# A change to a kernel

A Trainium2 kernel in Tile for eight cores. Each change is traced through the code before it is run; then its result is given, and at the end why.

## The inputs

From the reference program:

~~~python
D_MODEL = 1024
BATCH = 1
SEQ = 256
DEPTH = 1
ATTN_HEADS = 8
ATTN_HEAD_DIM = 64
ATTN_WIDTH = ATTN_HEADS * ATTN_HEAD_DIM
MOBA_BLOCK = 256
MOBA_TOPK = 3
MOBA_Q_BLOCK = 64
REL_BUCKETS = 32
REL_MAX_DISTANCE = 128
DN_HEADS = 4
DN_HEAD_K = 128
DN_HEAD_V = 128
DN_QK_WIDTH = DN_HEADS * DN_HEAD_K
DN_V_WIDTH = DN_HEADS * DN_HEAD_V
DN_CONV_WIDTH = 4
DN_CONV_CH = 2 * DN_QK_WIDTH + DN_V_WIDTH
DN_CHUNK = 64
D_MIX = ATTN_WIDTH + DN_V_WIDTH
IN_COLS = 4 * ATTN_WIDTH + DN_CONV_CH + DN_V_WIDTH + 2 * DN_HEADS
EPS = 1e-6
kernel_name = "hymba_moba_gated_deltanet_layer"
_drawn_inputs = setup_float32
def setup_float32(seed: int = 0) -> dict:
    key = jax.random.key(0)
    ks = jax.random.split(key, 12)
    f32 = jnp.float32
    x = jax.random.normal(ks[0], (BATCH, SEQ, D_MODEL), f32)
    rel_bias = 0.5 * jax.random.normal(ks[1], (REL_BUCKETS, ATTN_HEADS), f32)
    norm_w = 1.0 + 0.02 * jax.random.normal(ks[2], (DEPTH, D_MODEL), f32)
    w_in = jax.random.normal(ks[3], (DEPTH, D_MODEL, IN_COLS), f32) * D_MODEL ** -0.5
    q_norm_w = 1.0 + 0.02 * jax.random.normal(ks[4], (DEPTH, ATTN_HEAD_DIM), f32)
    k_norm_w = 1.0 + 0.02 * jax.random.normal(ks[5], (DEPTH, ATTN_HEAD_DIM), f32)
    conv_w = jax.random.normal(ks[6], (DEPTH, DN_CONV_WIDTH, DN_CONV_CH), f32) * DN_CONV_WIDTH ** -0.5
    a_log = jnp.log(jax.random.uniform(ks[7], (DEPTH, DN_HEADS), f32, minval=1.0, maxval=16.0))
    dt = jnp.exp(jax.random.uniform(ks[8], (DEPTH, DN_HEADS), f32,
                                    minval=math.log(1e-3), maxval=math.log(1e-1)))
    dt_bias = dt + jnp.log(-jnp.expm1(-dt))
    dn_norm_w = 1.0 + 0.02 * jax.random.normal(ks[9], (DEPTH, DN_HEAD_V), f32)
    w_out = jax.random.normal(ks[10], (DEPTH, D_MIX, D_MODEL), f32) * D_MIX ** -0.5
    return {"x": x, "rel_bias": rel_bias, "norm_w": norm_w, "w_in": w_in,
            "q_norm_w": q_norm_w, "k_norm_w": k_norm_w, "conv_w": conv_w,
            "a_log": a_log, "dt_bias": dt_bias, "dn_norm_w": dn_norm_w, "w_out": w_out}
def setup_float32(seed=0):
    import zlib
    import numpy as np
    out = dict(_drawn_inputs(seed))
    spreads = {}
    factors = {'norm_w': 4.033, 'q_norm_w': 8.0, 'k_norm_w': 8.0, 'dn_norm_w': 19.623, 'rel_bias': 5.633}
    for name, (base, spread) in spreads.items():
        noise = np.random.default_rng([zlib.crc32(name.encode()), seed]).standard_normal(out[name].shape)
        drawn = base * np.exp(spread * noise) if base else spread * noise
        out[name] = __import__('jax').numpy.asarray(drawn.astype(out[name].dtype))
    for name, factor in factors.items():
        out[name] = (out[name] * factor).astype(out[name].dtype)
    return out
def setup_inputs():
    return {k: jnp.asarray(v).astype(jnp.bfloat16) for k, v in setup_float32(0).items()}
~~~

## The kernel

This version passes the check below. Lines that stand in the diff are not repeated here, as marked.

~~~python
import math
from contextlib import ExitStack
import ml_dtypes
import numpy as np
from concourse import bass, mybir
AF = mybir.ActivationFunctionType
ALU = mybir.AluOpType
BF = mybir.dt.bfloat16
F32 = mybir.dt.float32
def input_shard_spec():
    return {}
def _bucket_onehot():
    u = np.arange(384)
    n = np.maximum(255 - u, 0)
    nf = np.maximum(n, 1).astype(np.float32)
    large = 16 + (np.log(nf / np.float32(16)) / np.float32(math.log(8.0)) * np.float32(16)).astype(np.int32)
    b = np.where(n < 16, n, np.minimum(large, 31))
    oh = np.zeros((33, 384), np.float32)
    for c in range(384):
        oh[b[c] if c <= 255 else 32, c] = 1.0
    return oh
def kernel(tc, ins, outs):
    nc = tc.nc
    x, w_in, w_out = ins["x"], ins["w_in"], ins["w_out"]
    out = outs[0]
    ET = mybir.EngineType
    r = np.arange(128)
    jj, ii = r[:, None], r[None, :]
    same = (jj // 16) == (ii // 16)
    masks = -np.concatenate([(ii > jj) & same, (ii > jj) & ~same], axis=1).astype(np.float32)
    mk_d = nc.inline_tensor(masks.astype(ml_dtypes.bfloat16), "mk_const")
    oh_d = nc.inline_tensor(_bucket_onehot().astype(ml_dtypes.bfloat16), "oh_const")
    with ExitStack() as es:
        pool = es.enter_context(tc.sbuf_pool(name="sb", bufs=1))
        pp = es.enter_context(tc.psum_pool(name="ps", bufs=7))
        dp = es.enter_context(tc.tile_pool(name="dr", bufs=1, space=bass.MemoryType.DRAM))
        es.enter_context(tc.manual_schedule(engines={ET.PE, ET.DVE, ET.Activation, ET.Pool, ET.SP}))
        def sb(shape, dt, name):
            return pool.tile(shape, dt, name=name)
        def ps(name, dt=F32):
            return pp.tile([128, 512 if dt == F32 else 1024], dt, name=name, tag="bank")
        x_sb = sb([128, 2, 1024], BF, "x_sb")
        xv = x[0].rearrange("(t p) d -> p t d", p=128)
        wv = w_in[0].rearrange("(k p) c -> p k c", p=128)
        nc.sync.dma_start(out=x_sb[:, 0], in_=xv[:, 0])
        nw = sb([8, 128], BF, "nw")
# ... lines 47 to 56 stand in the diff
        nc.gpsimd.memset(ones[:], 1.0)
        ident = sb([128, 128], BF, "ident")
        nc.gpsimd.affine_select(
            out=ident[:], in_=ones[:], pattern=[[-1, 128]], compare_op=ALU.is_equal, fill=0.0, base=0, channel_multiplier=1
        )
        ident = ident[:]
        dps = pp.tile([128, 512], F32, name="dps", tag="dps", bufs=1)
        def warm(n, cols=512):
            for _ in range(n):
                nc.tensor.matmul(dps[:, 0:cols], dum[:, 0:128], dum[:, 0:cols], start=True, stop=True)
        warm(4)
        pid = nc.partition_id()
        h = pid % 4
        base = (pid // 4) * 2048 + h * 128
        w_sb = sb([128, 4, 8, 128], BF, "w_sb")
        def load_w(eng, j):
            eng.dma_start(out=w_sb[:, j], in_=wv[:, :, bass.ds(base + 512 * j, 128)])
        load_w(nc.scalar, 1)
        nc.scalar.preload_act_table(AF.Tanh)
        ones32 = sb([128, 128], F32, "ones32")
        nc.gpsimd.memset(ones32[:], 1.0)
        ident32 = sb([128, 128], F32, "ident32")
        nc.gpsimd.tensor_copy(ident32[:], ident)
        mhalf = sb([128, 8], F32, "mhalf")
        nc.gpsimd.memset(mhalf[:], -0.5)
        half = sb([128, 2], F32, "half")
        nc.gpsimd.memset(half[:], 0.5)
        relb = sb([33, 2], BF, "relb")
        nc.gpsimd.memset(relb[:], -1e30)
        vps = ps("vps", BF)
        nc.tensor.transpose(vps[:, 0:8], nw[:], ident[0:8, 0:8])
        cols = sb([128, 8], F32, "cols")
        nc.vector.tensor_copy(cols[:], vps[:, 0:8])
        ssx = [sb([128, 1], F32, f"ssx{t}") for t in range(2)]
        hT = sb([128, 8, 256], BF, "hT")
        rx = sb([128, 2], F32, "rx")
# ... lines 93 to 120 stand in the diff
        with tc.If(pid >= 4) as cmp:
            _deltanet(nc, tc, sb, ps, locals())
        with cmp.Else():
            _attention(nc, tc, sb, ps, dp, locals())
        nc.sync.dma_start(
            out=wo[:], in_=w_out[0].rearrange("(k p) c -> p k c", p=128)[:, :, bass.ds(pid * 128, 128)]
        )
        nc.sync.dma_start(out=xres[:], in_=xv[:, :, bass.ds(pid * 128, 128)])
        yg = [sb([128, 8, 128], BF, f"yg{t}") for t in range(2)]
        fin = [sb([128, 8, 128], BF, f"fin{t}") for t in range(2)]
        osl = [sb([128, 128], BF, f"osl{t}") for t in range(2)]
        shared = [t_[:] for t_ in yg + fin]
        with tc.collective(replica_groups=[list(range(8))], shared_outs=shared, sems=4) as cc:
            s = cc.sems
            for t in range(2):
                inc = cc.remote_dma_broadcast_einops(yg[t][:], yT[t][:], remote_sem=s[t], repeat="R p f -> S p R f")
            for t in range(2):
                cc.wait_inc(s[t], inc, acquire=[yg[t][:]])
                op = ps("op")
                for k in range(8):
                    nc.tensor.matmul(op[:, 0:128], yg[t][:, k], wo[:, k], start=(k == 0), stop=(k == 7))
                nc.vector.tensor_tensor(osl[t][:], op[:, 0:128], xres[:, t], ALU.add)
                cc.remote_dma_broadcast_einops(fin[t][:], osl[t][:], remote_sem=s[2 + t], repeat="R p f -> S p R f")
            for t in range(2):
                cc.wait_inc(s[2 + t], inc, acquire=[fin[t][:]])
                (nc.sync if t == 0 else nc.scalar).dma_start(
# ... lines 147 to 279 stand in the diff
    m16, moff = mk[:, 0], mk[:, 1]
    load_w(nc.sync, 0)
    load_w(nc.sync, 3)
    def mm(o, l, r_, start=True, stop=True):
        nc.tensor.matmul(o, l, r_, start=start, stop=stop)
    def evac(dst, src, b):
        if b == 0:
            nc.vector.tensor_copy(dst, src)
        else:
            nc.scalar.copy(dst, src)
    raws, cvs, s2 = {}, {}, {}
    def proj_mm(j, k):
        if k == 0:
            raws[j] = ps(f"rp{j}")
        mm(raws[j][:, 0:256], w_sb[:, j, k], hT[:, k], k == 0, k == 7)
    def conv_mm(j, t):
        if t == 0:
            cvs[j] = ps(f"cv{j}")
        mm(cvs[j][:, 0:256], diag[:, t * 3 + j], pads[j][:, t : t + 256], t == 0, t == 3)
    def tanh(j):
        th = sb([128, 256], F32, f"th{j}")
        nc.scalar.activation(th[:], cvs[j][:, 0:256], AF.Tanh, scale=0.5)
        return th
# ... lines 303 to 308 stand in the diff
            if queue:
                queue.pop(0)()
            else:
                warm(1, 256)
    def drain():
        while queue:
            queue.pop(0)()
    pads = {}
    for j in (1, 2, 0):
        pads[j] = sb([128, 260], BF, f"pad{j}")
# ... lines 319 to 394 stand in the diff
    for t in range(4):
        conv_mm(2, t)
    for t in range(4):
        nc.scalar.activation(diag[:, t * 3], ident, AF.Copy, scale=cc[:, t * 3 : t * 3 + 1])
    thv = tanh(2)
    for k in range(8):
        proj_mm(0, k)
    E0 = sb([128, 2, 128], F32, "E0")
    E1 = sb([128, 128], F32, "E1")
    nc.vector.tensor_tensor_scan(
        E0[:].rearrange("p a b -> p (a b)"),
        ab_p[:, 0:256],
        btd[:, 0:2].rearrange("p a b -> p (a b)"),
        0.0,
        ALU.mult,
        ALU.add,
    )
    Es = (E0[:, 0], E1[:], E0[:, 1])
    E16 = sb([128, 2, 128], F32, "E16")
    Eof = sb([128, 2, 128], F32, "Eof")
    nc.gpsimd.tensor_tensor(E16[:, 0], Es[0], m16, ALU.mult)
    sske = sb([128, 2], F32, "sske")
    nc.vector.tensor_scalar(sske[:], ssk[:, 0:2], 4e-6, None, ALU.add)
    nc.vector.tensor_tensor_scan(E1[:], ab_p[:, 128:256], btd[:, 2], 0.0, ALU.mult, ALU.add)
# ... lines 419 to 428 stand in the diff
    B = [sb([128, 128], BF, f"B{b}") for b in range(2)]
    C10 = sb([128, 128], BF, "C10")
# ... lines 431 to 440 stand in the diff
            p = ps(name + "p")
            n = 0
            if which in ("both", "n"):
                mm(p[:, n : n + 128], XT[b], X[b])
                n += 128
            if which in ("both", "t"):
                mm(p[:, n : n + 128], X[b], XT[b])
                n += 128
            s = sb([128, n], BF, f"{name}{b}")
            evac(s[:], p[:, 0:n], b)
            res.append(s)
        if which == "both":
            return [s[:, 0:128] for s in res], [s[:, 128:256] for s in res]
        return [s[:] for s in res]
    def grow(L, terms, name, b_eng=(0, 1)):
        res = []
        for b in range(2):
            p = ps(name + "p")
            n = len(terms[b])
            for i, t_ in enumerate(terms[b]):
                mm(p[:, 0:128], ident, t_, i == 0, False)
            for i, t_ in enumerate(terms[b]):
                mm(p[:, 0:128], L[b], t_, False, i == n - 1)
            s = sb([128, 128], BF, f"{name}{b}")
            evac(s[:], p[:, 0:128], b_eng[b])
# ... lines 466 to 498 stand in the diff
        nc.tensor.transpose(vt[:, t * 128 : t * 128 + 128], v2[:, t * 128 : t * 128 + 128], ident)
    fill(2)
    Nl, NTl = [], []
    for b in range(2):
        p = ps("np")
        mm(p[:, 0:128], YT[b], B[b][:])
        mm(p[:, 128:256], B[b][:], YT[b])
        s = sb([128, 256], BF, f"n{b}")
# ... lines 507 to 523 stand in the diff
    sqq = sb([128, 256], BF, "sqq")
# ... lines 525 to 564 stand in the diff
        oa, ob = ps(f"oa{t}"), ps(f"ob{t}")
        for o in (oa, ob):
# ... lines 567 to 573 stand in the diff
        os_ = sb([128, 128], BF, f"os{t}")
        nc.vector.tensor_copy(os_[:], ob[:, 0:128])
        lg = sb([128, 1], F32, f"lg{t}")
        nc.vector.tensor_scalar(lg[:], ms[t][:], 1.0 / 128, e2[:, t : t + 1], ALU.mult, ALU.add)
        rt = sb([128, 1], F32, f"rt{t}")
        nc.gpsimd.tensor_tensor(rt[:], lg[:], mhalf[:, 0:1], ALU.pow)
        rts.append((os_, rt))
        fill(3)
    for t, (os_, rt) in enumerate(rts):
        dg = sb([128, 128], BF, f"rdg{t}")
        nc.vector.tensor_scalar(dg[:], ident, rt[:], None, ALU.mult)
# ... lines 585 to 590 stand in the diff
~~~

## The check

Each version is built for the chip and then run in the instruction-level simulator with its race detector on. The run must end, and the outputs must be finite and agree with the reference within bounds. A version can fail by a data race, a semaphore race, a deadlock, NaN or inf, wrong values, a read of memory that it has not written, or a refusal by the build. The simulator fills memory that was never written with NaN and refuses most reads of bytes that still belong to an earlier tile. Tile gives a tile its slot at its first write; tiles of one tag take their slots in the order in which the code first writes them, while other ready work may be reordered; a deadlock over slots is found when the kernel is built. The race detector takes semaphore waits and drains, with what follows from them, as order. Queue order serves between TensorE's matmuls and transposes, except in the row-tile case below; on another engine it does not order a compute instruction's write after an earlier compute instruction's read, whatever the distance. It also counts as data races, when nothing orders them, two engines on one PSUM bank and 32-partition quadrant, reads included; two matmuls from different row tiles of one tiling mode into one bank and quadrant; and two Pool instructions in which different Q7 cores both read or both write the same 16 partitions, the cores being counted from each operand's start partition. A wait on an engine's compute instruction covers its earlier compute instructions. Most reads of SBUF or PSUM bytes last written under another tensor's name are refused, padding included.

## Change 1, to the kernel above

~~~diff
--- before.py
+++ after.py
@@ -47,10 +47,7 @@
         nc.sync.dma_start(out=nw[:], in_=ins["norm_w"][0].rearrange("(k p) -> k p", p=128))
         nc.sync.dma_start(out=x_sb[:, 1], in_=xv[:, 1])
         wba = sb([128, 8, 8], BF, "wba")
-        nc.sync.dma_start(out=wba[:], in_=wv[:, :, 4096:4104])
         ab = sb([1, 8], BF, "ab")
-        nc.sync.dma_start(out=ab[:, 0:4], in_=ins["a_log"][0:1, :])
-        nc.sync.dma_start(out=ab[:, 4:8], in_=ins["dt_bias"][0:1, :])
         dum = sb([128, 512], BF, "dum")
         nc.vector.memset(dum[:], 0.0)
         ones = sb([128, 128], BF, "ones")
@@ -93,28 +90,34 @@
         rxd = sb([128, 2, 128], F32, "rxd")
         rbc = sb([128, 256], F32, "rbc")
         for t in range(2):
-            tp = ps("tp", BF)
-            for k in range(8):
-                nc.tensor.transpose(tp[:, k * 128 : k * 128 + 128], x_sb[:, t, k * 128 : k * 128 + 128], ident)
-            warm(4, 256)
+            for g in range(2):
+                tp = ps("tp", BF)
+                for k in range(4):
+                    kk = g * 4 + k
+                    nc.tensor.transpose(tp[:, k * 128 : k * 128 + 128], x_sb[:, t, kk * 128 : kk * 128 + 128], ident)
+                nc.vector.tensor_tensor(
+                    hT[:, g * 4 : g * 4 + 4, t * 128 : t * 128 + 128],
+                    tp[:, 0:512].rearrange("p (a b) -> p a b", a=4),
+                    cols[:, g * 4 : g * 4 + 4].unsqueeze(2).to_broadcast([128, 4, 128]),
+                    ALU.mult,
+                )
             junk = sb([128, 1024], BF, f"junk{t}")
             nc.scalar.activation(junk[:], x_sb[:, t], AF.Square, accum_out=ssx[t][:])
             msx = sb([128, 1], F32, f"msx{t}")
             nc.gpsimd.tensor_scalar(msx[:], ssx[t][:], 1.0 / 1024, 1e-6, ALU.mult, ALU.add)
             nc.gpsimd.tensor_tensor(rx[:, t : t + 1], msx[:], mhalf[:, 0:1], ALU.pow)
-            nc.vector.tensor_tensor(
-                hT[:, :, t * 128 : t * 128 + 128],
-                tp[:].rearrange("p (a b) -> p a b", a=8),
-                cols[:].unsqueeze(2).to_broadcast([128, 8, 128]),
-                ALU.mult,
-            )
-        for t in range(2):
-            nc.vector.tensor_scalar(rxd[:, t], ident32[:], rx[:, t : t + 1], None, ALU.mult)
+        warm(3, 256)
+        def diag_r():
+            for t in range(2):
+                nc.vector.tensor_scalar(rxd[:, t], ident32[:], rx[:, t : t + 1], None, ALU.mult)
         def bcast_r():
             rbp = ps("rbp")
             for t in range(2):
                 nc.tensor.matmul(rbp[:, t * 128 : t * 128 + 128], ones32[:], rxd[:, t], start=True, stop=True)
-            nc.scalar.copy(rbc[:], rbp[:, 0:256])
+            rbps.append(rbp)
+        rbps = []
+        def rbc_copy():
+            nc.scalar.copy(rbc[:], rbps[-1][:, 0:256])
         yT = [sb([128, 128], BF, f"yT{t}") for t in range(2)]
         wo = sb([128, 8, 128], BF, "wo")
         xres = sb([128, 2, 128], BF, "xres")
@@ -147,133 +150,196 @@
                     out=out[0, t * 128 : t * 128 + 128, :], in_=fin[t][:].rearrange("p r c -> p (r c)")
                 )
 def _attention(nc, tc, sb, ps, dp, c):
-    w_sb, hT, rx, ident, yT, bcast_r, h, ins, oh_d, load_w = (
-        c[n] for n in ("w_sb", "hT", "rx", "ident", "yT", "bcast_r", "h", "ins", "oh_d", "load_w")
+    w_sb, hT, rx, ident, yT, bcast_r, diag_r, h, ins, oh_d, load_w, mhalf, relb, rbc, warm = (
+        c[n]
+        for n in (
+            "w_sb", "hT", "rx", "ident", "yT", "bcast_r", "diag_r", "h", "ins", "oh_d", "load_w", "mhalf", "relb",
+            "rbc", "warm",
+        )
     )
-    mhalf = c["mhalf"]
     load_w(nc.sync, 0)
-    load_w(nc.sync, 2)
-    relb = c["relb"]
     nc.sync.dma_start(out=relb[0:32, :], in_=ins["rel_bias"][:, bass.ds(h * 2, 2)])
     oh = sb([33, 384], BF, "oh")
     nc.sync.dma_start(out=oh[:], in_=oh_d[:, :])
+    load_w(nc.sync, 2)
     qkn = sb([2, 128], BF, "qkn")
-    for hh in range(2):
-        nc.sync.dma_start(out=qkn[0:1, hh * 64 : hh * 64 + 64], in_=ins["q_norm_w"][0:1, :])
-        nc.sync.dma_start(out=qkn[1:2, hh * 64 : hh * 64 + 64], in_=ins["k_norm_w"][0:1, :])
+    for i, n in enumerate(("q_norm_w", "k_norm_w")):
+        nc.sync.dma_start(
+            out=qkn[i : i + 1, :].rearrange("a (b d) -> a b d", b=2),
+            in_=ins[n][0:1, :].unsqueeze(1).to_broadcast([1, 2, 64]),
+        )
     load_w(nc.sync, 3)
-    bias = sb([128, 2, 256], BF, "bias")
+    qk = [sb([128, 256], BF, f"qk{t}") for t in range(2)]
+    v = [sb([128, 128], BF, f"v{t}") for t in range(2)]
+    sq = [sb([128, 256], F32, f"sq{t}") for t in range(2)]
+    ss = sb([128, 2, 4], F32, "ss")
+    ms = sb([128, 2, 4], F32, "ams")
+    rs = sb([128, 2, 4], F32, "ars")
+    rb = [sb([33, 128], BF, f"rb{hd}") for hd in range(2)]
     for hd in range(2):
-        rb = sb([33, 128], BF, f"rb{hd}")
-        nc.gpsimd.tensor_copy(rb[:], relb[:, hd : hd + 1].to_broadcast([33, 128]))
-        gp = ps("gp")
-        nc.tensor.matmul(gp[:, 0:384], rb[:], oh[:], start=True, stop=True)
-        gs = sb([128, 384], BF, f"gs{hd}")
-        nc.scalar.copy(gs[:], gp[:, 0:384])
-        scr = dp.tile([128 * 384], BF, name=f"scr{hd}")
-        nc.sync.dma_start(out=scr[:].rearrange("(p u) -> p u", u=384), in_=gs[:])
-        skew = scr[127 : 127 + 128 * 383].rearrange("(p u) -> p u", u=383)[:, 0:256]
-        nc.sync.dma_start(out=bias[:, hd], in_=skew)
-    qkv = sb([128, 2, 384], BF, "qkv")
-    sq = sb([128, 2, 256], F32, "sq")
-    ss = sb([128, 8], F32, "ss")
+        nc.gpsimd.tensor_copy(rb[hd][:], relb[:, hd : hd + 1].to_broadcast([33, 128]))
+    diag_r()
+    qkps = []
     for t in range(2):
         qp = ps("qp")
+        qkps.append(qp)
         for k in range(8):
             nc.tensor.matmul(
-                qp[:, 0:384].rearrange("p (j c) -> p j c", j=3),
+                qp[:, 0:256].rearrange("p (j c) -> p j c", j=2),
                 hT[:, k, t * 128 : t * 128 + 128],
-                w_sb[:, 0:3, k],
+                w_sb[:, 0:2, k],
                 start=(k == 0),
                 stop=(k == 7),
             )
-        nc.vector.tensor_scalar(qkv[:, t], qp[:, 0:384], rx[:, t : t + 1], None, ALU.mult)
-        nc.scalar.activation(sq[:, t], qkv[:, t, 0:256], AF.Square)
+    gps = []
+    for hd in range(2):
+        gp = ps("gp")
+        gps.append(gp)
+        nc.tensor.matmul(gp[:, 0:384], rb[hd][:], oh[:], start=True, stop=True)
+    for t in range(2):
+        nc.vector.tensor_scalar(qk[t][:], qkps[t][:, 0:256], rx[:, t : t + 1], None, ALU.mult)
+        nc.scalar.activation(sq[t][:], qk[t][:], AF.Square)
+    bias = [sb([128, 256], BF, f"bias{hd}") for hd in range(2)]
+    scrs = []
+    for hd in range(2):
+        gs = sb([128, 384], BF, f"gs{hd}")
+        nc.scalar.copy(gs[:], gps[hd][:, 0:384])
+        scr = dp.tile([128 * 384], BF, name=f"scr{hd}")
+        scrs.append(scr)
+        nc.sync.dma_start(out=scr[:].rearrange("(p u) -> p u", u=384), in_=gs[:])
+    for hd in range(2):
+        skew = scrs[hd][127 : 127 + 128 * 383].rearrange("(p u) -> p u", u=383)[:, 0:256]
+        nc.sync.dma_start(out=bias[hd][:], in_=skew)
+    for t in range(2):
         nc.vector.tensor_reduce(
-            ss[:, t * 4 : t * 4 + 4], sq[:, t].rearrange("p (a b) -> p a b", b=64), mybir.AxisListType.X, ALU.add
-        )
-    ms = sb([128, 8], F32, "ams")
-    nc.vector.tensor_scalar(ms[:], ss[:], 1.0 / 64, 1e-6, ALU.mult, ALU.add)
-    rs = sb([128, 8], F32, "ars")
-    nc.gpsimd.tensor_tensor(rs[:], ms[:], mhalf[:], ALU.pow)
+            ss[:, t], sq[t][:].rearrange("p (a b) -> p a b", b=64), mybir.AxisListType.X, ALU.add
+        )
+        nc.vector.tensor_scalar(ms[:, t], ss[:, t], 1.0 / 64, 1e-6, ALU.mult, ALU.add)
+        nc.gpsimd.tensor_tensor(rs[:, t], ms[:, t], mhalf[:, 0:4], ALU.pow)
+    bcast_r()
+    c["rbc_copy"]()
+    vp = [ps("vp0"), ps("vp1")]
+    for t in range(2):
+        for k in range(8):
+            nc.tensor.matmul(
+                vp[t][:, 0:128], hT[:, k, t * 128 : t * 128 + 128], w_sb[:, 2, k], start=(k == 0), stop=(k == 7)
+            )
+        nc.scalar.activation(v[t][:], vp[t][:, 0:128], AF.Copy, scale=rx[:, t : t + 1])
     qps = ps("qps", BF)
     nc.tensor.transpose(qps[:, 0:2], qkn[:], ident[0:2, 0:2])
     qkc = sb([128, 2], F32, "qkc")
     nc.vector.tensor_copy(qkc[:], qps[:, 0:2])
     wqk = sb([128, 1], F32, "wqk")
     nc.vector.tensor_scalar(wqk[:], qkc[:, 0:1], qkc[:, 1:2], 0.125, ALU.mult, ALU.mult)
-    qn = sb([128, 2, 256], BF, "qn")
-    qT = sb([128, 256], BF, "qT")
-    kT = sb([128, 256], BF, "kT")
-    tq = ps("tq", BF)
-    for t in range(2):
-        nc.vector.tensor_tensor(
-            qn[:, t].rearrange("p (a b) -> p a b", b=64),
-            qkv[:, t, 0:256].rearrange("p (a b) -> p a b", b=64),
-            rs[:, t * 4 : t * 4 + 4].unsqueeze(2).to_broadcast([128, 4, 64]),
-            ALU.mult,
-        )
-        nc.tensor.transpose(tq[:, t * 128 : t * 128 + 128], qn[:, t, 0:128], ident)
-        nc.tensor.transpose(tq[:, 256 + t * 128 : 256 + t * 128 + 128], qn[:, t, 128:256], ident)
-    nc.vector.tensor_scalar(qT[:], tq[:, 0:256], wqk[:], None, ALU.mult)
-    nc.scalar.copy(kT[:], tq[:, 256:512])
     zp = ps("azp")
     for k in range(8):
         nc.tensor.matmul(zp[:, 0:256], w_sb[:, 3, k], hT[:, k], start=(k == 0), stop=(k == 7))
-    bcast_r()
-    rbc = c["rbc"]
+    qT = sb([128, 256], BF, "qT")
+    kT = sb([128, 256], BF, "kT")
+    tq, tk = ps("tq", BF), ps("tk", BF)
+    for t in range(2):
+        ts = slice(t * 128, t * 128 + 128)
+        qn = sb([128, 256], BF, f"qn{t}")
+        nc.vector.tensor_tensor(
+            qn[:].rearrange("p (a b) -> p a b", b=64),
+            qk[t][:].rearrange("p (a b) -> p a b", b=64),
+            rs[:, t].unsqueeze(2).to_broadcast([128, 4, 64]),
+            ALU.mult,
+        )
+        nc.tensor.transpose(tq[:, ts], qn[:, 0:128], ident)
+        nc.tensor.transpose(tk[:, ts], qn[:, 128:256], ident)
+        warm(3, 256)
+    nc.vector.tensor_scalar(qT[:], tq[:, 0:256], wqk[:], None, ALU.mult)
+    nc.scalar.copy(kT[:], tk[:, 0:256])
     zr = sb([128, 256], F32, "zr")
     nc.vector.tensor_tensor(zr[:], zp[:, 0:256], rbc[:], ALU.mult)
     th = sb([128, 256], F32, "zth")
     nc.scalar.activation(th[:], zr[:], AF.Tanh, scale=0.5)
+    units = [(t, hd) for t in range(2) for hd in range(2)]
+    nm = [sb([128, 1], F32, f"nm{u}") for u in range(4)]
+    ls = [sb([128, 1], F32, f"ls{u}") for u in range(4)]
+    rl = [sb([128, 1], F32, f"rl{u}") for u in range(4)]
+    pt = [sb([128, 256], BF, f"p{u}") for u in range(4)]
+    dg = [sb([128, 128], BF, f"dg{u}") for u in range(4)]
+    pT = [sb([128, 256], BF, f"pT{u}") for u in range(4)]
+    sps = []
+    for t, hd in units:
+        hs = slice(hd * 64, hd * 64 + 64)
+        n = 128 * (t + 1)
+        sp = ps("sp")
+        sps.append(sp)
+        nc.tensor.matmul(sp[:, 0:n], ident, bias[hd][:, 256 - n : 256], start=True, stop=False)
+        nc.tensor.matmul(sp[:, 0:n], qT[hs, t * 128 : t * 128 + 128], kT[hs, 0:n], start=False, stop=True)
+    def s_max(u):
+        n = 128 * (units[u][0] + 1)
+        nc.vector.tensor_reduce(nm[u][:], sps[u][:, 0:n], mybir.AxisListType.X, ALU.max, negate=True)
+        nc.scalar.activation(pt[u][:, 0:n], sps[u][:, 0:n], AF.Exp, bias=nm[u][:], accum_out=ls[u][:])
+    ot = {}
     sz = sb([128, 256], F32, "sz")
+    def s_out(u):
+        t, hd = units[u]
+        n = 128 * (t + 1)
+        hs = slice(hd * 64, hd * 64 + 64)
+        nc.vector.reciprocal(rl[u][:], ls[u][:])
+        nc.vector.tensor_scalar(dg[u][:], ident, rl[u][:], None, ALU.mult)
+        ptp = ps("ptp")
+        for jt in range(t + 1):
+            js = slice(jt * 128, jt * 128 + 128)
+            nc.tensor.matmul(ptp[:, js], pt[u][:, js], dg[u][:], start=True, stop=True)
+        warm(3, 256)
+        if u % 2 == 0:
+            nc.vector.tensor_copy(pT[u][:, 0:n], ptp[:, 0:n])
+        else:
+            nc.scalar.copy(pT[u][:, 0:n], ptp[:, 0:n])
+    def s_val(u):
+        t, hd = units[u]
+        hs = slice(hd * 64, hd * 64 + 64)
+        if hd == 0:
+            ot[t] = ps("ot")
+        for jt in range(t + 1):
+            nc.tensor.matmul(
+                ot[t][hs, 0:128],
+                v[jt][:, hd * 64 : hd * 64 + 64],
+                pT[u][:, jt * 128 : jt * 128 + 128],
+                start=(jt == 0),
+                stop=(jt == t),
+            )
+        if hd == 1:
+            nc.vector.scalar_tensor_tensor(
+                yT[t][:], ot[t][:, 0:128], 0.5, sz[:, t * 128 : t * 128 + 128], ALU.mult, ALU.mult
+            )
+    s_max(0)
+    s_max(1)
     nc.vector.scalar_tensor_tensor(sz[:], th[:], 1.0, zr[:], ALU.add, ALU.mult)
-    nm = sb([128, 4], F32, "nm")
-    ls = sb([128, 4], F32, "ls")
-    rl = sb([128, 4], F32, "rl")
-    for hd in range(2):
-        hs = slice(hd * 64, hd * 64 + 64)
-        ptp = ps("ptp")
-        for t in range(2):
-            u = hd * 2 + t
-            n = 128 * (t + 1)
-            sp = ps("sp")
-            nc.tensor.matmul(sp[:, 0:n], qT[hs, t * 128 : t * 128 + 128], kT[hs, 0:n], start=True, stop=False)
-            nc.tensor.matmul(sp[:, 0:n], ident, bias[:, hd, 256 - n : 256], start=False, stop=True)
-            nc.vector.tensor_reduce(nm[:, u : u + 1], sp[:, 0:n], mybir.AxisListType.X, ALU.max, negate=True)
-            pt = sb([128, 256], BF, f"p{u}")
-            nc.scalar.activation(pt[:, 0:n], sp[:, 0:n], AF.Exp, bias=nm[:, u : u + 1], accum_out=ls[:, u : u + 1])
-            nc.vector.reciprocal(rl[:, u : u + 1], ls[:, u : u + 1])
-            dg = sb([128, 128], BF, f"dg{u}")
-            nc.vector.tensor_scalar(dg[:], ident, rl[:, u : u + 1], None, ALU.mult)
-            for jt in range(t + 1):
-                o = t * 128 if jt == 0 else 256
-                nc.tensor.matmul(ptp[:, o : o + 128], pt[:, jt * 128 : jt * 128 + 128], dg[:], start=True, stop=True)
-        pT = sb([128, 384], BF, f"pT{hd}")
-        nc.vector.tensor_copy(pT[:], ptp[:, 0:384])
-        ot = ps("ot")
-        nc.tensor.matmul(ot[hs, 0:256], qkv[:, 0, 256 + hd * 64 : 320 + hd * 64], pT[:, 0:256], start=True, stop=False)
-        nc.tensor.matmul(
-            ot[hs, 128:256], qkv[:, 1, 256 + hd * 64 : 320 + hd * 64], pT[:, 256:384], start=False, stop=True
-        )
-        for t in range(2):
-            cs = slice(t * 128, t * 128 + 128)
-            nc.vector.scalar_tensor_tensor(yT[t][hs, :], ot[hs, cs], 0.5, sz[hs, cs], ALU.mult, ALU.mult)
+    s_max(2)
+    s_out(0)
+    s_max(3)
+    s_out(1)
+    s_val(0)
+    s_out(2)
+    s_val(1)
+    s_out(3)
+    s_val(2)
+    s_val(3)
 def _deltanet(nc, tc, sb, ps, c):
-    w_sb, wba, hT, rx, ident, ident32, ones, ones32, ab, yT, bcast_r, h, ins, mk_d, load_w, rbc, warm, mhalf, half = (
+    w_sb, wba, hT, rx, ident, ident32, ones, ones32, ab, yT, bcast_r, h, ins, mk_d, load_w, rbc, warm, mhalf, half, diag_r, rbc_copy = (
         c[n]
         for n in (
             "w_sb", "wba", "hT", "rx", "ident", "ident32", "ones", "ones32", "ab", "yT", "bcast_r", "h", "ins",
-            "mk_d", "load_w", "rbc", "warm", "mhalf", "half",
+            "mk_d", "load_w", "rbc", "warm", "mhalf", "half", "diag_r", "rbc_copy",
         )
     )
     blocks = ((0, 0), (1, 1), (0, 1))
+    wv = c["wv"]
+    nc.sync.dma_start(out=wba[:], in_=wv[:, :, 4096:4104])
     vec = sb([13, 128], BF, "vec")
     nc.sync.dma_start(
         out=vec[0:12, :],
         in_=ins["conv_w"][0].rearrange("t (g c) -> (t g) c", c=512)[:, bass.ds(h * 128, 128)],
     )
     nc.sync.dma_start(out=vec[12:13, :], in_=ins["dn_norm_w"][0:1, :])
+    nc.sync.dma_start(out=ab[:, 0:4], in_=ins["a_log"][0:1, :])
+    nc.sync.dma_start(out=ab[:, 4:8], in_=ins["dt_bias"][0:1, :])
     load_w(nc.sync, 2)
     mk = sb([128, 2, 128], BF, "mk")
     nc.sync.dma_start(out=mk[:].rearrange("p a b -> p (a b)"), in_=mk_d[:, :])
@@ -303,6 +369,10 @@
     def silu(j, th):
         s2[j] = sb([128, 256], BF, f"s2{j}")
         nc.vector.scalar_tensor_tensor(s2[j][:], th[:], 1.0, cvs[j][:, 0:256], ALU.add, ALU.mult)
+    def pad_pool(j):
+        rs_ = sb([128, 256], F32, f"raw{j}")
+        nc.scalar.copy(rs_[:], raws[j][:, 0:256])
+        nc.gpsimd.tensor_tensor(pads[j][:, 3:259], rs_[:], rbc[:], ALU.mult)
     queue = []
     def fill(n):
         for _ in range(n):
@@ -319,76 +389,87 @@
         nc.gpsimd.memset(pads[j][:, 0:4], 0.0)
     btd = sb([128, 3, 128], F32, "btd")
     nc.gpsimd.memset(btd[:, 1], 0.0)
+    vps2 = ps("vps2", BF)
+    nc.tensor.transpose(vps2[:, 0:13], vec[:], ident[0:13, 0:13])
+    bap = ps("bap")
+    for t in range(2):
+        for k in range(8):
+            mm(bap[:, t * 8 : t * 8 + 8], hT[:, k, t * 128 : t * 128 + 128], wba[:, k], k == 0, k == 7)
     abp = ps("abp")
     mm(abp[:, 0:8], ones[0:1, :], ab[:])
+    for k in range(4):
+        proj_mm(1, k)
+    bcast_r()
+    for k in range(4, 8):
+        proj_mm(1, k)
+    cc = sb([128, 16], F32, "cc")
+    nc.vector.tensor_copy(cc[:, 0:13], vps2[:, 0:13])
+    diag = sb([128, 12, 128], BF, "diag")
+    def tap_dve(i):
+        nc.vector.tensor_scalar(diag[:, i], ident, cc[:, i : i + 1], None, ALU.mult)
+    tap_dve(1)
+    diag_r()
     par = sb([128, 2], F32, "par")
     nc.vector.tensor_copy(par[:], abp[:, bass.ds(h, 2, 4)])
     aneg = sb([128, 1], F32, "aneg")
     nc.scalar.activation(aneg[:], par[:, 0:1], AF.Exp)
-    bap = ps("bap")
-    for t in range(2):
-        for k in range(8):
-            mm(bap[:, t * 8 : t * 8 + 8], hT[:, k, t * 128 : t * 128 + 128], wba[:, k], k == 0, k == 7)
-    bcast_r()
-    for k in range(8):
-        proj_mm(1, k)
-    vps2 = ps("vps2", BF)
-    nc.tensor.transpose(vps2[:, 0:13], vec[:], ident[0:13, 0:13])
-    ba = sb([128, 2, 2], F32, "ba")
-    nc.vector.tensor_tensor(
-        ba[:],
-        bap[:, 0:16].rearrange("p (t c) -> p t c", t=2)[:, :, bass.ds(h, 2, 4)],
-        rx[:].unsqueeze(2).to_broadcast([128, 2, 2]),
-        ALU.mult,
-    )
-    nc.vector.tensor_scalar(aneg[:], aneg[:], -1.0, None, ALU.mult)
     ua = sb([128, 2], F32, "ua")
-    nc.vector.tensor_scalar(ua[:], ba[:, :, 1], par[:, 1:2], None, ALU.add)
-    cc = sb([128, 16], F32, "cc")
+    bb = sb([128, 2], F32, "bb")
+    for t in range(2):
+        nc.vector.tensor_scalar(
+            ua[:, t : t + 1], bap[:, bass.ds(h + (t * 8 + 4), 1)], rx[:, t : t + 1], par[:, 1:2], ALU.mult, ALU.add
+        )
+    for t in range(2):
+        nc.vector.tensor_scalar(
+            bb[:, t : t + 1], bap[:, bass.ds(h + t * 8, 1)], rx[:, t : t + 1], None, ALU.mult
+        )
     nab = sb([128, 2], F32, "nab")
     nc.vector.scalar_tensor_tensor(nab[:], ua[:], -1.0, ua[:], ALU.mult, ALU.min)
+    nc.vector.tensor_scalar(aneg[:], aneg[:], -1.0, None, ALU.mult)
+    tap_dve(4)
     amx = sb([128, 2], F32, "amx")
     nc.vector.tensor_scalar(amx[:], ua[:], 0.0, aneg[:], ALU.max, ALU.mult)
-    nc.vector.tensor_copy(cc[:, 0:13], vps2[:, 0:13])
+    tap_dve(7)
+    tap_dve(10)
     en = sb([128, 2], F32, "en")
     nc.scalar.activation(en[:], nab[:], AF.Exp)
     em = sb([128, 2], F32, "em")
     nc.scalar.activation(em[:], amx[:], AF.Exp)
     thb = sb([128, 2], F32, "thb")
-    nc.scalar.activation(thb[:], ba[:, :, 0], AF.Tanh, scale=0.5)
+    nc.scalar.activation(thb[:], bb[:], AF.Tanh, scale=0.5)
     nc.gpsimd.tensor_scalar(en[:], en[:], 1.0, None, ALU.add)
     al = sb([128, 2], F32, "al")
     nc.gpsimd.tensor_tensor(al[:], en[:], aneg[:].to_broadcast([128, 2]), ALU.pow)
     nc.gpsimd.tensor_tensor(al[:], al[:], em[:], ALU.mult)
-    diag = sb([128, 12, 128], BF, "diag")
-    for t in range(4):
-        nc.vector.tensor_scalar(diag[:, t * 3 + 1], ident, cc[:, t * 3 + 1 : t * 3 + 2], None, ALU.mult)
+    rbc_copy()
     nc.vector.tensor_tensor(pads[1][:, 3:259], raws[1][:, 0:256], rbc[:], ALU.mult)
     for t in range(4):
         nc.scalar.activation(diag[:, t * 3 + 2], ident, AF.Copy, scale=cc[:, t * 3 + 2 : t * 3 + 3])
+    for k in range(4):
+        proj_mm(2, k)
     for t in range(4):
         conv_mm(1, t)
     th = tanh(1)
-    for k in range(8):
+    for k in range(4, 8):
         proj_mm(2, k)
     beta = sb([128, 2], F32, "beta")
     nc.vector.tensor_scalar(beta[:], thb[:], 1.0, 0.5, ALU.add, ALU.mult)
+    ald = sb([128, 2, 128], F32, "ald")
+    for t in range(2):
+        nc.vector.tensor_scalar(ald[:, t], ident32[:], al[:, t : t + 1], None, ALU.mult)
+    for t in range(2):
+        nc.vector.tensor_scalar(btd[:, 2 * t], ident32[:], beta[:, t : t + 1], None, ALU.mult)
+    ab_p = ps("ab_p")
+    for t in range(2):
+        mm(ab_p[:, t * 128 : t * 128 + 128], ones32[:], ald[:, t])
     silu(1, th)
-    for t in range(2):
-        nc.vector.tensor_scalar(btd[:, 2 * t], ident32[:], beta[:, t : t + 1], None, ALU.mult)
-    ald = sb([128, 2, 128], F32, "ald")
-    for t in range(2):
-        nc.vector.tensor_scalar(ald[:, t], ident32[:], al[:, t : t + 1], None, ALU.mult)
     k2 = s2[1]
+    pad_pool(2)
     sqk = sb([128, 256], BF, "sqk")
     nc.scalar.activation(sqk[:], k2[:], AF.Square)
-    nc.vector.tensor_tensor(pads[2][:, 3:259], raws[2][:, 0:256], rbc[:], ALU.mult)
     kk = ps("kk")
     for b, (jt, it) in enumerate(blocks):
         mm(kk[:, b * 128 : b * 128 + 128], k2[:, jt * 128 : jt * 128 + 128], k2[:, it * 128 : it * 128 + 128])
-    ab_p = ps("ab_p")
-    for t in range(2):
-        mm(ab_p[:, t * 128 : t * 128 + 128], ones32[:], ald[:, t])
     ssk = ps("ssk")
     for t in range(2):
         mm(ssk[:, t : t + 1], sqk[:, t * 128 : t * 128 + 128], ones[:, 0:1])
@@ -419,10 +500,6 @@
     nc.gpsimd.tensor_tensor(E16[:, 1], Es[1], m16, ALU.mult)
     gam = sb([128, 2], F32, "gam")
     nc.vector.reciprocal(gam[:], sske[:])
-    for b in range(2):
-        nc.gpsimd.tensor_tensor(Eof[:, b], Es[b], moff, ALU.mult)
-    rinv = sb([128, 2], F32, "rinv")
-    nc.gpsimd.tensor_tensor(rinv[:], sske[:], half[:], ALU.pow)
     DT = [sb([128, 128], BF, f"DT{b}") for b in range(2)]
     D = [sb([128, 128], BF, f"D{b}") for b in range(2)]
     BT = [sb([128, 128], BF, f"BT{b}") for b in range(2)]
@@ -431,10 +508,23 @@
     kb = [kk[:, b * 128 : b * 128 + 128] for b in range(3)]
     for b in range(2):
         nc.vector.scalar_tensor_tensor(DT[b][:], kb[b], gam[:, b : b + 1], E16[:, b], ALU.mult, ALU.mult)
+    for b in range(2):
         tp = ps("dtp", BF)
         nc.tensor.transpose(tp[:, 0:128], DT[b][:], ident)
-        evac(D[b][:], tp[:, 0:128], b)
-        fill(2)
+        evac(D[b][:], tp[:, 0:128], 1 - b)
+        fill(1)
+    kg = sb([128, 3, 128], F32, "kg")
+    pad_pool(0)
+    for b, g in ((0, 0), (1, 1), (2, 0)):
+        nc.scalar.activation(kg[:, b], kb[b], AF.Copy, scale=gam[:, g : g + 1])
+    for b in range(2):
+        nc.gpsimd.tensor_tensor(Eof[:, b], Es[b], moff, ALU.mult)
+    for b in range(2):
+        nc.gpsimd.tensor_tensor(BT[b][:], kg[:, b], Eof[:, b], ALU.mult)
+    rinv = sb([128, 2], F32, "rinv")
+    nc.gpsimd.tensor_scalar(rinv[:], sske[:], 0.25, None, ALU.mult)
+    nc.gpsimd.tensor_tensor(rinv[:], rinv[:], half[:], ALU.pow)
+    nc.gpsimd.tensor_tensor(C10[:], kg[:, 2], Es[2], ALU.mult)
     def square(XT, X, name, which="both"):
         res = []
         for b in range(2):
@@ -466,33 +556,25 @@
             res.append(s[:])
         return res
     Dl, DTl = [d[:] for d in D], [d[:] for d in DT]
-    def pad_pool(j):
-        rs_ = sb([128, 256], F32, f"raw{j}")
-        nc.scalar.copy(rs_[:], raws[j][:, 0:256])
-        nc.gpsimd.tensor_tensor(pads[j][:, 3:259], rs_[:], rbc[:], ALU.mult)
     D2, D2T = square(DTl, Dl, "d2")
-    nc.vector.scalar_tensor_tensor(C10[:], kb[2], gam[:, 0:1], Es[2], ALU.mult, ALU.mult)
-    pad_pool(0)
+    silu(2, thv)
+    v2 = s2[2]
     fill(3)
     D4, D4T = square(D2T, D2, "d4")
     P2 = grow(D2, [[DTl[b], ident] for b in range(2)], "p2")
-    for b in range(2):
-        nc.vector.scalar_tensor_tensor(BT[b][:], kb[b], gam[:, b : b + 1], Eof[:, b], ALU.mult, ALU.mult)
+    fill(2)
+    D8 = square(D4T, D4, "d8", "n")
+    P3 = grow(D4, [[p] for p in P2], "p3")
     for t in range(4):
-        queue.append(lambda t=t: conv_mm(0, t))
-    D8 = square(D4T, D4, "d8", "n")
-    silu(2, thv)
-    v2 = s2[2]
-    P3 = grow(D4, [[p] for p in P2], "p3")
-    fill(4)
+        conv_mm(0, t)
     thq = tanh(0)
     for k in range(8):
         queue.append(lambda k=k: proj_mm(3, k))
     btp = [ps("btp0", BF), ps("btp1", BF)]
+    YT = grow(D8, [[p] for p in P3], "p4")
     for b in range(2):
         nc.tensor.transpose(btp[b][:, 0:128], BT[b][:], ident)
-        evac(B[b][:], btp[b][:, 0:128], b)
-    YT = grow(D8, [[p] for p in P3], "p4")
+        evac(B[b][:], btp[b][:, 0:128], 1 - b)
     vt = ps("vt", BF)
     V = sb([128, 2, 128], BF, "V")
     for t in range(2):
@@ -507,17 +589,17 @@
         evac(s[:], p[:, 0:256], b)
         Nl.append(s[:, 0:128])
         NTl.append(s[:, 128:256])
-    for t in range(2):
-        nc.vector.tensor_scalar(V[:, t], vt[:, t * 128 : t * 128 + 128], rinv[:, t : t + 1], 0.5, ALU.mult, ALU.mult)
     ytp = ps("ytp", BF)
     nc.tensor.transpose(ytp[:, 0:128], YT[1], ident)
     Y1 = sb([128, 128], BF, "Y1")
-    nc.scalar.copy(Y1[:], ytp[:, 0:128])
+    nc.vector.tensor_copy(Y1[:], ytp[:, 0:128])
+    for t in range(2):
+        nc.scalar.activation(V[:, t], vt[:, t * 128 : t * 128 + 128], AF.Copy, scale=rinv[:, t : t + 1])
     fill(2)
+    N2, N2T = square(NTl, Nl, "n2")
     z0p = ps("z0p")
     mm(z0p[:, 0:128], YT[0], V[:, 0])
     Z0 = sb([128, 128], BF, "Z0")
-    N2, N2T = square(NTl, Nl, "n2")
     nc.vector.tensor_copy(Z0[:], z0p[:, 0:128])
     silu(0, thq)
     q2 = s2[0]
@@ -525,40 +607,51 @@
     nc.scalar.activation(sqq[:], q2[:], AF.Square)
     cur = [Z0[:], Y1[:]]
     cur = grow(NTl, [[x_] for x_ in cur], "w0")
-    fill(2)
-    N4T = square(N2T, N2, "n4", "t")
-    cur = grow(N2T, [[x_] for x_ in cur], "w1")
-    qk = ps("qk")
-    PT = sb([128, 3, 128], BF, "PT")
-    for b, (jt, it) in enumerate(blocks):
-        mm(qk[:, b * 128 : b * 128 + 128], k2[:, jt * 128 : jt * 128 + 128], q2[:, it * 128 : it * 128 + 128])
-    ssq = ps("ssq")
-    for t in range(2):
-        mm(ssq[:, t : t + 1], sqq[:, t * 128 : t * 128 + 128], ones[:, 0:1])
     drain()
     zs = sb([128, 256], F32, "zs")
     thz = sb([128, 256], F32, "thz")
     sz = sb([128, 256], F32, "sz")
+    zraw = sb([128, 256], F32, "zraw")
+    N4T = square(N2T, N2, "n4", "t")
+    nc.scalar.copy(zraw[:], raws[3][:, 0:256])
+    nc.gpsimd.tensor_tensor(zs[:], zraw[:], rbc[:], ALU.mult)
+    qk = ps("qk")
+    PT = sb([128, 3, 128], BF, "PT")
+    pblocks = ((0, 0), (0, 1), (1, 1))
+    for b, (jt, it) in enumerate(pblocks):
+        mm(qk[:, b * 128 : b * 128 + 128], k2[:, jt * 128 : jt * 128 + 128], q2[:, it * 128 : it * 128 + 128])
+    ssq = ps("ssq")
+    for t in range(2):
+        mm(ssq[:, t : t + 1], sqq[:, t * 128 : t * 128 + 128], ones[:, 0:1])
+    cur = grow(N2T, [[x_] for x_ in cur], "w1")
+    nc.vector.scalar_tensor_tensor(PT[:, 2], qk[:, 256:384], gam[:, 1:2], E1[:], ALU.mult, ALU.mult)
+    fill(2)
     cur = grow(N4T, [[x_] for x_ in cur], "w2")
-    nc.vector.tensor_tensor(zs[:], raws[3][:, 0:256], rbc[:], ALU.mult)
-    for b, (jt, it) in enumerate(blocks):
-        nc.vector.scalar_tensor_tensor(
-            PT[:, b], qk[:, b * 128 : b * 128 + 128], gam[:, jt : jt + 1], Es[b], ALU.mult, ALU.mult
-        )
+    nc.vector.scalar_tensor_tensor(
+        PT[:, 0:2].rearrange("p a b -> p (a b)"),
+        qk[:, 0:256],
+        gam[:, 0:1],
+        E0[:].rearrange("p a b -> p (a b)"),
+        ALU.mult,
+        ALU.mult,
+    )
+    nc.scalar.activation(thz[:], zs[:], AF.Tanh, scale=0.5)
+    nc.gpsimd.tensor_tensor(sz[:], thz[:], zs[:], ALU.mult)
+    nc.gpsimd.tensor_tensor(sz[:], sz[:], zs[:], ALU.add)
+    W0, F1 = cur
+    fill(1)
+    rp_ = ps("r1p")
+    mm(rp_[:, 0:128], C10[:], W0)
+    hp = ps("hp")
+    mm(hp[:, 0:128], F1, PT[:, 2])
+    R1 = sb([128, 128], BF, "R1")
+    nc.vector.tensor_tensor(R1[:], V[:, 1], rp_[:, 0:128], ALU.subtract)
+    HT = sb([128, 128], BF, "HT")
+    nc.scalar.copy(HT[:], hp[:, 0:128])
     e2 = sb([128, 2], F32, "e2")
     nc.vector.tensor_scalar(e2[:], ssq[:, 0:2], 4e-6, 1.28e-4, ALU.add, ALU.mult)
-    nc.scalar.activation(thz[:], zs[:], AF.Tanh, scale=0.5)
-    W0, F1 = cur
-    hp = ps("hp")
-    rp_ = ps("r1p")
-    mm(rp_[:, 0:128], C10[:], W0)
-    mm(hp[:, 0:128], F1, PT[:, 1])
-    HT = sb([128, 128], BF, "HT")
-    nc.scalar.copy(HT[:], hp[:, 0:128])
-    R1 = sb([128, 128], BF, "R1")
-    nc.vector.tensor_tensor(R1[:], V[:, 1], rp_[:, 0:128], ALU.subtract)
-    nc.gpsimd.tensor_scalar(cc[:, 13:14], cc[:, 12:13], 0.5, None, ALU.mult)
-    nc.vector.scalar_tensor_tensor(sz[:], thz[:], 1.0, zs[:], ALU.add, ALU.mult)
+    dnw = sb([128, 1], F32, "dnw")
+    nc.vector.tensor_scalar(dnw[:], cc[:, 12:13], 0.5, None, ALU.mult)
     ms = [sb([128, 1], F32, f"ms{t}") for t in range(2)]
     rts = []
     for t in range(2):
@@ -567,7 +660,7 @@
             if t == 0:
                 mm(o[:, 0:128], PT[:, 0], W0)
             else:
-                mm(o[:, 0:128], PT[:, 2], W0, True, False)
+                mm(o[:, 0:128], PT[:, 1], W0, True, False)
                 mm(o[:, 0:128], HT[:], R1[:], False, True)
         sqj = sb([128, 128], F32, f"sqj{t}")
         nc.scalar.activation(sqj[:], oa[:, 0:128], AF.Square, accum_out=ms[t][:])
@@ -585,6 +678,6 @@
         yp = ps("yp")
         mm(yp[:, 0:128], os_[:], dg[:])
         nc.vector.scalar_tensor_tensor(
-            yT[t][:], yp[:, 0:128], cc[:, 13:14], sz[:, t * 128 : t * 128 + 128], ALU.mult, ALU.mult
+            yT[t][:], yp[:, 0:128], dnw[:], sz[:, t * 128 : t * 128 + 128], ALU.mult, ALU.mult
         )
         fill(4)
~~~

### Trace

1. Hunks in the diff's order.
   - Preamble: the `wba` and `ab` loads leave the common part.
   - hT: the transposes go in groups of four, with four `tp` banks in place of two. The `rxd` writes move into a function `diag_r`, `bcast_r` keeps the matmuls, and `rbc_copy` does the copy to `rbc`.
   - `_attention`: rewritten with split tiles (`qk`, `v`, `sq`, `bias`, `pT`), V projected apart, per-unit softmax in `s_max`, `s_out` and `s_val`.
   - `_deltanet` head: loads `wba` and `ab`, and adds `pad_pool`.
   - `_deltanet` projections: `bap`, `bcast_r`, taps, `diag_r`, `ua` and `bb` are reordered.
   - `_deltanet` solve: `kg`, `Eof`, `BT`, `rinv`, `C10` go through Pool, and `conv_mm(0)` is no longer queued.
   - Tail: `PT` order becomes `pblocks`, with `zraw`, `dnw`, `R1` and `HT`.

2. hT loop. For t=0, g=0, four transposes fill `tp[:, 0:512]` as BF, 1024 bytes of a 2 KiB bank. The multiply takes `cols[:, 0:4]` broadcast to [128,4,128] and writes `hT[:, 0:4, 0:128]`. For t=1, g=1, kk is 4..7 and the target is `hT[:, 4:8, 128:256]`. All eight k and both t are written, and `cols` is copied from `vps` first. One PSUM input per VectorE instruction; legal.

3. Names. `rbps = []` follows `def bcast_r` but precedes any call. `locals()` carries `diag_r`, `rbc_copy` and `wv`, all defined before the `tc.If`. `wba` and `ab` are loaded in `_deltanet`, their only user, before `bap` and `abp` are issued. Those reads have writers.

4. Who writes `rxd`? In the old code `nc.vector.tensor_scalar(rxd[:, t], ident32[:], rx[:, t : t + 1], ...)` stood in the common part, before either branch. That write is now only in the body of `diag_r`, so each branch must call it before `bcast_r`.
   - `_attention`: `diag_r()` comes after the `rb` copies, `bcast_r()` only after the `rs` loop. Written first.
   - `_deltanet`: the order needs a line-by-line reading, next.

5. `_deltanet`, code order after `btd`: `vps2` transpose; `bap` matmuls; `abp`; `for k in range(4): proj_mm(1, k)`; `bcast_r()`; `for k in range(4, 8): proj_mm(1, k)`; `cc` copy; `tap_dve(1)`; `diag_r()`. The call `bcast_r()` therefore issues `nc.tensor.matmul(rbp[:, 0:128], ones32[:], rxd[:, 0], ...)` and the t=1 matmul before the statements that write `rxd`.
   Could an earlier call exist in this function? The lines from its start to this point are all printed, in the listing or in the diff: loads, `evac`, `proj_mm`, `tanh`, `silu`, `pad_pool`, `fill`, `pads`, `btd`. None writes `rxd`. The common part only creates it with `rxd = sb([128, 2, 128], F32, "rxd")`.

6. Could the framework turn the order round? Dependencies are traced in the order of the code: a read followed by a write gives a write-after-read edge, so the `diag_r` write is made to wait for the matmul, never the reverse. `tc.manual_schedule` names all engines, and nothing printed orders the VectorE write ahead. So on cores 4..7 the matmuls take in `rxd` with no writer on any schedule.
   Could it be masked by the other branch? `_attention` runs on other cores (pid < 4) and is traced afterwards, so it supplies no bytes to these cores. The pool has `bufs=1` and the tile its own name, so no earlier contents count as its data either. At that read `rxd` has not even had the first write that would give it a slot.

7. Consequence. With memory that was never written holding NaN, `rbp` would be NaN. `rbc_copy()` would carry it to `rbc`, then to `pads[1]` through `raws[1] * rbc`, and on to every `k2`. The read itself comes ahead of these, so the first failure is a read of unwritten memory.

8. Attention banks, tag "bank", seven slots: qp0, qp1, gp0, gp1, rbp, vp0, vp1 fill them. `qps` takes qp0, `azp` qp1, `tq` gp0, `tk` gp1, and sp0 to sp3 take those of rbp (after `rbc_copy`), vp0, vp1 and `qps` in some order. `ptp0`, `ptp1` and `ot[0]` follow `azp`, `tq` and `tk` in some order, which `zr`, `qT` and `kT` have read; `ptp2` follows sp0, read by `s_max(0)`; `ptp3` and `ot[1]` likely follow sp1 and sp2. Each reused slot's readers are issued earlier, so no cycle over slots.

9. Attention scores. Unit u=0 (t=0, n=128) uses `bias[hd][:, 128:256]`, written whole by its skew DMA, started with `start=True`; the qk matmul over 64 rows adds with `start=False`. For u=3, n=256. `s_val(1)` writes `ot[0][64:128]` beside rows 0..63: different quadrants, so its `start=True` clears only its own bits. `sz` is written before the first `s_val`. Values are consistent.

10. Deltanet solve. `rinv` is now (0.25·sske)^0.5 = 0.5·sske^0.5, matching the dropped 0.5 on `V`. `pblocks` makes PT[0]=(0,0), PT[1]=(0,1), PT[2]=(1,1). E0 holds blocks (0,0) and (0,1), E1 holds (1,1). The uses `PT[:, 1]` with W0 and `PT[:, 2]` with F1 agree. `sz` = thz·zs + zs equals the old form. `kg` and `Eof` put PSUM data into SBUF before Pool reads it, as Pool's lack of PSUM access requires.

11. Weighing. The attention branch and the algebra of the solve hold on the lines seen. The exchanged calls `bcast_r()` and `diag_r()` in `_deltanet` are certain on every schedule and come before anything else in doubt. The forecast is a refused or NaN read of `rxd`, never written at that point. A build-time refusal of the same read is the lesser possibility.

Verdict before the run: it reads memory that it has not written, or goes out of bounds (chance of passing: 3 in 100).

### Result

The version read memory that it had not written, or went out of bounds.

~~~text
concourse.bass_interp.WorkerFailure: Worker process crashed during simulation: 5 (exit code 1), 6 (exit code 1), 7 (exit code 1), 8 (exit code 1)
Worker 5 raised RuntimeError: Attempt to read data for sbuf tensor rxd_150 (id: 24) accessed memory that's uninitialized
(The other workers' errors are in this exception's `raised`, and on stderr.)
~~~

## Trying a fix

Step 5 found it: in `_deltanet`, `bcast_r()` precedes `diag_r()`. The message's uninitialized `rxd_150` is tile `rxd`; likely its workers 5 to 8 are the four cores with `pid >= 4`. The write must precede the matmuls; moving it up keeps `bcast_r()` between the projection halves.

~~~diff
--- before.py
+++ after.py
@@ -400,4 +400,5 @@
     for k in range(4):
         proj_mm(1, k)
+    diag_r()
     bcast_r()
     for k in range(4, 8):
@@ -409,5 +410,4 @@
         nc.vector.tensor_scalar(diag[:, i], ident, cc[:, i : i + 1], None, ALU.mult)
     tap_dve(1)
-    diag_r()
     par = sb([128, 2], F32, "par")
     nc.vector.tensor_copy(par[:], abp[:, bass.ds(h, 2, 4)])
~~~

Both halves of `rxd` are now written before the `rbp` matmuls, which gain a wait for them. `diag_r` needs only `ident32` and `rx`, made in the common part, so it closes no cycle; no tile is added and the bank order stays. The solve and tail never ran on valid data, so a hidden race or wrong value remains possible, but the algebra in step 10 holds. Chance of passing: 88 in 100.

The patched version passed the check.

The pass confirms that `rxd` is written before the `rbp` matmuls, and that no second fault that the check reports lay behind the first; the patched version was not run on a chip. The patch cures the fault. It gives up the place of the `cc` copy and `tap_dve(1)` ahead of the `rxd` writes in VectorE's order. Moving `bcast_r()` below `diag_r()` should also serve.

## Why change 1 failed

Dependencies follow program order, so a read that stands before the only write of its bytes gets no edge from that write. The rule that such a read fails comes from the check's text. Before change 1 the common part wrote `rxd` ahead of both branches.

A chip would be harmed too (not run): the code makes `rbc` from bytes that nothing in the kernel had yet written at that read, and `pads` multiply by it.

The trace in hindsight. The forecast was right, and by the true cause. Step 5 decided it, by setting `bcast_r()` against the later `diag_r()`; step 6 closed the idea that the framework could turn the order round. Step 10 has a false detail: "`kg` and `Eof` put PSUM data into SBUF". Only `kg` copies PSUM (`kb[b]`); `Eof` is a Pool product of `Es[b]` and `moff`, both SBUF tiles, so the conclusion about Pool stands. Step 1 is loose on `kg` too: `nc.scalar.activation` writes it, and Pool only reads it. Step 6's remark that `rxd` had no slot yet is not confirmed by the message. The result settles that the build accepts such a read, which rules out the lesser possibility of step 11. The patched version keeps what steps 8 to 10 cover, and it passed.

To carry over. When a write is moved out of common code into a function that each branch must call, find in every branch the first read of that buffer, including reads inside other helper functions, and check that the call to the writer precedes it.
